# A change to a kernel

A Trainium2 kernel in raw Bass. Each change is traced through the code before it is run; then its result is given, and at the end why.

## The inputs

From the reference program:

~~~python
D_MODEL = 1024
BATCH = 1
SEQ = 256
DEPTH = 2
GRID_W = 64
CTX_LEN = 256
HEAD_DIM = 64
NORM_EPS = 1e-6
POOL_WIDTH = D_MODEL // 4
POOL_WINDOWS = (2, 4, 8, 16)
POOL_GROUP = POOL_WIDTH // 4
GLA_WIDTH = D_MODEL // 4
GLA_DK = 64
GLA_DV = 64
GLA_HEADS = GLA_WIDTH // GLA_DV
GLA_GATE_RANK = 16
GLA_GATE_NORM = 16.0
GLA_CHUNK = 64
ATTN_WIDTH = D_MODEL // 2
ATTN_Q_HEADS = ATTN_WIDTH // HEAD_DIM
ATTN_KV_HEADS = ATTN_Q_HEADS // 4
ATTN_KV_WIDTH = ATTN_KV_HEADS * HEAD_DIM
Q_BLOCK = 128
ROPE_THETA = 10000.0
MLP_HIDDEN = 4 * D_MODEL
IN_SIZES = (POOL_WIDTH,
            GLA_HEADS * GLA_DK, GLA_HEADS * GLA_DK,
            GLA_WIDTH, GLA_WIDTH,
            GLA_GATE_RANK, GLA_GATE_RANK,
            ATTN_WIDTH, ATTN_KV_WIDTH, ATTN_KV_WIDTH)
IN_WIDTH = sum(IN_SIZES)
MIX_WIDTH = POOL_WIDTH + GLA_WIDTH + ATTN_WIDTH
FOX_HEADS = 4
FOX_HEAD_DIM = 64
MOBA_HEADS = 4
MOBA_HEAD_DIM = 64
MOBA_BLOCK = 256
MOBA_TOPK = 3
MOBA_Q_CHUNK = 32
MLA_HEADS = 8
def setup_inputs(seed=0):
    out = dict(first_inputs(seed))
    for name, value in second_inputs(seed + 1).items():
        if name != "x":
            out[name + "_2"] = value
    return out
def setup_inputs(seed=0):
    import zlib
    import numpy as np
    out = dict(_drawn_inputs(seed))
    spreads = {}
    factors = {'g_mix': 3.351,
     's_pool': 3.046,
     'b_gate': 8.0,
     'g_gla': 8.0,
     'g_q': 8.0,
     'g_k': 8.0,
     'g_q_lat_2': 4.394}
    for name, (base, spread) in spreads.items():
        noise = np.random.default_rng([zlib.crc32(name.encode()), seed]).standard_normal(out[name].shape)
        drawn = base * np.exp(spread * noise) if base else spread * noise
        out[name] = __import__('jax').numpy.asarray(drawn.astype(out[name].dtype))
    for name, factor in factors.items():
        out[name] = (out[name] * factor).astype(out[name].dtype)
    return out
~~~

## The kernel

This version passes the check below. Parts that the changes do not touch are left out, as marked.

~~~python
import math
import numpy as np
import concourse.bass as bass
from concourse import mybir
from contextlib import ExitStack
D = 1024
P = 128
KT = D // P
L = 2
S = 256
TS = S // P
MODC = 512
# ... lines 13 to 16 left out
EPS = 1e-6
# ... lines 18 to 50 left out
    key = MODS[12 * i + 2 * part]
# ... lines 52 to 59 left out
    def take(m):
        got = mods[:m]
        del mods[:m]
        return got
# ... lines 64 to 80 left out
PLACE = {key: i for i, key in enumerate(key for key in LOADS if key[0][:3] != "par")}
def landed():
    at, out = [0] * NSLOT, {}
    for key, i in PLACE.items():
# ... lines 85 to 115 left out
def counter():
    seen = {}
    def nth(sem, k=1):
        seen[sem.name] = seen.get(sem.name, 0) + k
        return seen[sem.name]
    return nth
def trunks(nc, a, out):
# ... lines 123 to 128 left out
    with ctx:
        def sb(name, shape):
            return ctx.enter_context(nc.sbuf_tensor(name, shape, f32))
        def sem(name):
            return ctx.enter_context(nc.semaphore(name))
# ... lines 134 to 137 left out
        actT_r = nc.alloc_sbuf_tensor_at("actT_r", [P, KT, 512], f32r, offset=base)
        ring_r = nc.alloc_sbuf_tensor_at("ring_r", [P, NSLOT, SLOT], f32r, offset=base + 4 * KT * 512)
        arena_r = nc.alloc_sbuf_tensor_at("arena_r", [P, ARENA], f32r, offset=base + 4 * (KT * 512 + NSLOT * SLOT))
        X = sb("X", [P, 4, D])
        params = sb("params", [P, 3972])
        GA = sb("GA", [P, 2, D])
# ... lines 144 to 151 left out
        modT = sb("modT", [P, 2, KT, 2])
# ... lines 153 to 161 left out
        ms = sb("ms", [P, 64])
        rs = sb("rs", [P, 64])
        neghalf = sb("neghalf", [P, 64])
        ss = sb("ss", [P, 48])
# ... lines 166 to 214 left out
        act2_lo, act2_lo_r = actT[:, :, S:2 * S], actT_r[:, :, S:2 * S]
        tmpx = params[:, 0:1024].rearrange("p (a n) -> p a n", a=2)
        y2 = params[:, 0:2048].rearrange("p (t n) -> p t n", t=2)
# ... lines 218 to 248 left out
        junk2 = params[:, 2560:3072]
        bank = [ctx.enter_context(nc.psum_tensor(f"bank{i}", [P, 512], f32)) for i in range(5)]
        twin = ctx.enter_context(nc.psum_tensor("twin", [P, 2, 512], f32))
        last_bank = ctx.enter_context(nc.psum_tensor("bank7", [P, 512], f32))
        VB, AB, SB, MB, GB = bank[0:2], (bank[2], bank[4]), (twin[:, 0, :], twin[:, 1, :]), bank[3], [last_bank]
        names = """cons_in slot_read par_in ga_in m_filled t5_stored t5_in out_stored
            v_filled v_emptied a_filled a_emptied s_filled s_emptied g_filled g_emptied v_step a_step
# ... lines 256 to 262 stand in the diff
         x_in, gf_in, x_ready, sq_ready, xn_ready, zlog_ready, la_ready, exps_in, exps_out, qk_ready,
# ... lines 264 to 270 stand in the diff
        def slot(key):
            return ring[:, PLACE[key] % NSLOT, :]
        def normal(n):
            return xn if n <= 2 * L else y2
        def extent(buf, key):
            kind, l, c = key
            k_, n = KT, MODC
# ... lines 278 to 291 left out
        def after(key):
            i = SPLITS.index(key) + 1
            return [] if i == len(SPLITS) or key[0][:2] == "in" and SPLITS[i][0][:3] == "out" else [SPLITS[i]]
# ... lines 295 to 315 left out
        mark = {}
        handed = []
# ... lines 318 to 325 left out
        def _(sp):
            order = list(PLACE)
            def landed(*key):
                sp.wait_ge(slot_in[PLACE[key] % NSLOT], LANDED[key])
            for key in LOADS:
                kind, l, c = key
                if kind == "par1":
                    if l > 0:
                        sp.wait_ge(x_ready, updates(kind, l))
                    sp.dma_start(params[:, 0:p1n], a["par1"][l]).then_inc(par_in, 16)
                    continue
                if kind == "par2a":
                    sp.wait_ge(slot_read, SPLITS.index(("down1", 1, 0) if l == 0 else ("up2", 0, 0)) + 1)
                    sp.dma_start(small2, a["par2"][l, :, PAR2_BIG:p2n]).then_inc(late_in, 16)
                    continue
                if kind == "par2b":
                    sp.wait_ge(x_ready, updates("par2", l))
# ... lines 343 to 387 left out
            sp.wait_ge(x_ready, updates("par2", L))
            sp.dma_start(out[0].rearrange("(t p) d -> p t d", p=P), X[:, 0:2, :]).then_inc(out_stored, 16)
            sp.wait_ge(out_stored, 16)
        @block.tensor
        def _(pe):
# ... lines 393 to 397 left out
            def take(r):
                banks, filled, emptied = rings[r]
                if k[r] >= len(banks):
                    pe.wait_ge(emptied, k[r] - len(banks) + 1)
                k[r] += 1
                return banks[(k[r] - 1) % len(banks)], filled
# ... lines 404 to 406 left out
            def mm(out_, lhsT, rhs, start=True, stop=True, inc=None):
                ins = nc.tensor.matmul(out_, lhsT, rhs, start=start, stop=stop)
                if inc is not None:
                    ins.then_inc(inc, 1)
# ... lines 411 to 413 left out
            def tr(out_, in_, inc=None):
                n = in_.shape[0]
                ins = nc.tensor.transpose(out_, in_, ident[0:n, 0:n])
                if inc is not None:
                    ins.then_inc(inc, 1)
                elif k["unread"]:
                    ins.then_inc(slot_read, 1)
                    k["unread"] -= 1
# ... lines 422 to 429 left out
                    pe.wait_ge(wp_ready, P_SPLITS.index(key) + 1)
                k["open"] = 1
                return upper(key), lower(key)
            def three(out_, lhs, rhs, first, last, inc=None):
# ... lines 434 to 441 stand in the diff
                        k["turned"] -= 1
                    three(out_, lhs(i), rhs(i), i == order[0], i == order[-1], inc if i == order[-1] else None)
            def contract(out_, lhs, rhs, inc, n=KT):
                for i in range(n):
                    mm(out_, lhs(i), rhs(i), i == 0, i == n - 1, inc if i == n - 1 else None)
# ... lines 447 to 462 left out
            def mod_columns(b):
# ... lines 464 to 466 left out
                for j in range(4):
                    mm(bk[:, 32 * j:32 * j + n], part_sums[:, b % 2, j * P:(j + 1) * P], const("each32")[:, 0:n],
                       inc=filled if j == 3 else None)
            def gate(i, part, vec, half):
# ... lines 471 to 473 left out
                mm(bk[:, :], const("each32")[:, one:one + 1].broadcast_to([P, P]), part_sums[:, b % 2, :], inc=filled)
            def gates_of(i):
                return [(vec, half) for half in range(2) for vec in range(vectors(i))]
            def turn(tiles, width, src):
                for ft in range(KT):
                    b, filled = take("va"[ft % 2])
                    for n, t in enumerate(tiles):
                        tr(b[:, n * P:(n + 1) * P], src(ft, t), filled if n == len(tiles) - 1 else None)
            def normed(tiles, n):
# ... lines 483 to 488 stand in the diff
                if j == jobs_until(l, 1):
                    pe.wait_ge(par_in, nth(par_in, 16))
                    done("v", mark["job", l, j - 1][0])
                    done("a", mark["job", l, j - 1][1])
                    b, filled = take("s")
                    for t in range(4):
                        tr(b[0:32, t * P:(t + 1) * P], u[:, t, RF:RF + 32], filled if t == 3 else None)
# ... lines 496 to 501 left out
            def heads(l):
# ... lines 503 to 510 left out
                for g in range(2):
                    b, filled = take("v")
                    for t in range(4):
                        for e in range(2):
                            mm(b[64 * e:64 * e + 64, t * P:(t + 1) * P], u[:, t, AK + 64 * g:AK + 64 * g + 64],
                               ident, inc=filled if t == 3 and e == 1 else None)
                mark["kT", l] = k["v"]
            def decays(l):
                pe.wait_ge(la_ready, nth(la_ready))
                b, filled = take("a")
                for t in range(4):
                    for j in range(4):
                        mm(b[:, 4 * t + j:4 * t + j + 1], la[:, t, j * P:(j + 1) * P], const("up16")[:, P - 1:P],
                           inc=filled if t == 3 and j == 3 else None)
# ... lines 525 to 575 left out
            def gated_values(l, t):
                done("v", mark["St", l])
                pe.wait_ge(AT_ready, nth(AT_ready))
                for par_ in range(2):
                    po = 64 * par_
                    b, filled = take("v")
                    for hp in range(2):
# ... lines 583 to 586 left out
                        for d in dirs:
                            j = 2 * d + hp
                            last = d == dirs[-1]
# ... lines 590 to 604 left out
            def pooled(l):
                n = S if l == L - 1 else 512
                done("a", mark["mT", l])
                for g in range(2):
                    b, filled = take("v")
                    mm(b[:, 0:n], par1("wpool").rearrange("p (g n) -> p g n", g=2)[:, g, :], mT[:, g, 0:n],
                       inc=filled)
# ... lines 612 to 671 left out
            def layer1(l):
# ... lines 673 to 705 left out
                for q in range(4):
# ... lines 707 to 716 left out
                    for half in range(2):
                        w = weights(("down1", l, 2 * q + half))
                        for t in tiles1(l):
                            b, filled = take("v")
                            for i in range(KT):
                                if t == 0 and half == 0:
                                    pe.wait_ge(hid_ready, nth(hid_ready))
                                three(b[:, :], [hid_hi[:, t, i, :], hid_lo_r[:, t, i, :]],
                                      [x[:, i, :] for x in w], i == 0, i == KT - 1, filled if i == KT - 1 else None)
                    if l == 0:
# ... lines 727 to 734 stand in the diff
                        mark["w2"] = weights(("in2", l, c))
# ... lines 736 to 742 stand in the diff
                def turned_heads(src, tok, rows, hp, r):
                    b, filled = take(r)
                    for e in range(2):
                        for t in range(TS):
                            tr(b[0:rows, S * e + t * P:S * e + (t + 1) * P], src(t, 2 * hp + e),
                               filled if e == 1 and t == 1 else None)
                    mark[tok, l, r, hp] = k[r]
                def scores(j):
# ... lines 751 to 756 left out
                    for e, h in enumerate(hs):
                        if kind == "fox":
                            lhs, rhs = qfT[0:66, h, q * P:(q + 1) * P], kfT[0:66, h, 0:n]
                        elif kind == "moba":
                            lhs, rhs = qmT[:, h, q * P:(q + 1) * P], kmT[:, h, 0:n]
                        else:
                            lhs, rhs = qcT[0:96, h, q * P:(q + 1) * P], kcT[0:96, h, 0:n]
                        mm(b[:, n * e:n * e + n], lhs, rhs, inc=filled if h == hs[-1] else None)
                def weights_turned(j):
                    pe.wait_ge(p2_ready, nth(p2_ready))
# ... lines 767 to 779 left out
                def pair_turned(pr):
                    b, filled = take("v")
                    for i in range(2):
                        ft = 2 * pr + i
# ... lines 784 to 787 left out
                def latents_turned(t, r):
                    b, filled = take(r)
                    for i in range(4):
                        mm(b[:, i * P:(i + 1) * P], mix2[:, t, (4 + i) * P:(5 + i) * P], diag2[:, 4 + t, :],
                           inc=filled if i == 3 else None)
# ... lines 793 to 796 left out
                pe.wait_ge(lf_ready, nth(lf_ready))
# ... lines 798 to 801 left out
                pe.wait_ge(lat_ready, nth(lat_ready))
# ... lines 803 to 814 left out
                pe.wait_ge(qa_ready, nth(qa_ready))
# ... lines 816 to 849 left out
                for j in range(AHEAD, len(STEPS2) + AHEAD):
# ... lines 851 to 856 left out
                    if j == AHEAD:
                        pe.wait_ge(heads_ready, nth(heads_ready))
# ... lines 859 to 871 left out
                        latents_turned(0, "v")
                def mixed(t):
                    return lambda i: [x[i // 4][:, i % 4, t * P:(t + 1) * P] for x in (mix_hi2, mix_lo2)]
                gate(L + l, 2, 0, 0)
# ... lines 876 to 881 stand in the diff
                for i in range(4):
                    three(banks[1][0][:, :], mixed(1)(i), [x[:, i, :] for x in w], i == 0, False)
                pe.wait_ge(mixt_ready, nth(mixt_ready))
                latents_turned(1, "a")
                done("a", mark["mix2", l, 3])
                for i in range(4, KT):
                    three(banks[1][0][:, :], mixed(1)(i), [x[:, i, :] for x in w], False, i == KT - 1,
                          banks[1][1] if i == KT - 1 else None)
                gate(L + l, 2, 0, 1)
                w = weights(("out2", l, 1))
# ... lines 892 to 897 stand in the diff
                    for m in range(2):
                        b, filled = take("s")
                        for g in range(2):
                            linear(b[:, S * g:S * (g + 1)],
                                   lambda i: [x[:, i, S * g + m * P:S * g + (m + 1) * P] for x in w],
# ... lines 903 to 908 stand in the diff
                            for i in range(k0, k1):
                                if t == 0 and half == 0:
                                    pe.wait_ge(hid_ready, nth(hid_ready))
                                three(b[:, :], [x[:, i, t * P:(t + 1) * P] for x in (hid2_hi, hid2_lo_r)],
# ... lines 913 to 931 left out
        def _(dve):
# ... lines 933 to 935 left out
            def step(ins, signal=v_step):
                ins.then_inc(signal, 1)
                dve.wait_ge(signal, nth(signal))
            def filled(r="v"):
                banks, s = {"v": (VB, v_filled), "s": (SB, s_filled), "g": (GB, g_filled)}[r]
                n = nth(s)
                dve.wait_ge(s, n)
                return banks[(n - 1) % len(banks)]
            def emptied(ins, r="v"):
                ins.then_inc(v_emptied if r == "v" else s_emptied, 1)
            def tt(o, x, y, op):
                return v.tensor_tensor(o, x, y, op)
            def minus_abs(x):
                return v.scalar_tensor_tensor(out=x, in0=x, scalar=-1.0, in1=x, op0=ALU.mult, op1=ALU.min)
            def power(ins, at, n):
                ins.then_inc(ms_ready, 1)
                handed.append(("power", at, n))
                dve.wait_ge(rstd_ready, nth(rstd_ready))
# ... lines 954 to 968 left out
            def modulate(i, half):
                m = vectors(i) if i != 1 or half else 2
                gain = gcol[:, (0 if i < L else 2) + half, i % L, :]
                shift, scale = [modc[:, b % 2, at:at + 2, :, 0:m].rearrange("p h j v -> p (h j) v")
# ... lines 973 to 982 left out
            def norm_tile(t, n):
                dve.wait_ge(sq_ready, nth(sq_ready))
                rstd([(t, 1, D)])
                step(v.tensor_scalar(normal(n)[:, t, :], X[:, t, :], rs[:, t:t + 1], None, ALU.mult), xn_ready)
            def split(keys):
                for key in keys:
                    if key in P_SPLITS and ("split", key) not in handed:
                        handed.append(("split", key))
                    if key not in V_SPLITS:
                        continue
                    part = slice(0, min(share(key), lower(key).shape[1]))
# ... lines 994 to 1001 stand in the diff
                ks = slice(4 * part, 4 * part + 4)
                step(tt(lower(key)[:, ks], extent(slot(key), key)[:, ks], upper(key)[:, ks].bitcast(f32), ALU.subtract),
                     w_ready if part else v_step)
            def rest(lo, lo_r, hi, signal):
                step(tt(lo_r, lo, hi.bitcast(f32), ALU.subtract), signal)
            def turned(tiles, lo, lo_r):
                n = P * len(tiles)
                for ft in range(KT):
                    if ft % 2 == 0:
                        b = filled()
                        for s in range(len(tiles) // 2):
                            step(v.tensor_scalar(lo[:, ft, S * s:S * s + S], b[:, S * s:S * s + S],
                                                 modT[:, 1, ft, s:s + 1], modT[:, 0, ft, s:s + 1], ALU.mult, ALU.add),
                                 v_emptied if s == len(tiles) // 2 - 1 else v_step)
                        step(v.tensor_copy(actT_r[:, ft, 0:n], lo[:, ft, 0:n]))
# ... lines 1017 to 1022 stand in the diff
                        b = filled()
                        step(v.tensor_copy(lo[:, ft, 0:n], b[:, 0:n]), v_emptied)
                        step(v.tensor_copy(actT_r[:, ft, 0:n], lo[:, ft, 0:n]))
                        rest(lo[:, ft, 0:n], lo_r[:, ft, 0:n], actT_r[:, ft, 0:n], act_ready)
                    else:
                        handed.append(("rest", lo_r[:, ft, 0:n], lo[:, ft, 0:n], actT_r[:, ft, 0:n]))
# ... lines 1029 to 1042 left out
            def ak_sums():
# ... lines 1044 to 1048 left out
                v.tensor_scalar(ms[:, 0:40], ss[:, 0:40], 1.0 / 64, EPS, ALU.mult, ALU.add).then_inc(ms_ready, 1)
# ... lines 1050 to 1064 left out
            def beside_in1(l, j):
# ... lines 1066 to 1082 left out
                if t in tiles1(l):
                    dve.wait_ge(a_emptied, mark["job", l, j - 1][1])
# ... lines 1085 to 1087 left out
                for t in range(4):
                    if j != k_done + 2 + t:
                        continue
                    if t == 0:
                        dve.wait_ge(rstd_ready, nth(rstd_ready))
# ... lines 1093 to 1103 left out
            def decays(l):
                for t in range(4):
                    dve.wait_ge(a_emptied, mark["dec", l] + 1 + t)
# ... lines 1107 to 1109 left out
            def states(l):
                for n, pair in enumerate(STATES):
                    for d, (t, to) in enumerate(pair):
                        b = filled()
                        for hp in range(2):
                            j = 2 * d + hp
                            o = St[:, to, 64 * j:64 * j + 64]
                            part = b[:, 64 * hp:64 * hp + 64]
                            if n == 0:
                                ins = v.tensor_copy(o, part)
                            else:
                                ins = v.scalar_tensor_tensor(out=o, in0=St[:, t, 64 * j:64 * j + 64],
# ... lines 1122 to 1124 left out
            def differences(l, t):
                dve.wait_ge(a_emptied, mark["bT", l, t])
# ... lines 1127 to 1166 left out
            def gated_sums(l):
# ... lines 1168 to 1172 left out
                v.tensor_scalar(ms[:, 0:4 * n], ss[:, 0:4 * n], 1.0 / 64, EPS, ALU.mult, ALU.add).then_inc(ms_ready, 1)
                handed.append(("power", 0, 4 * n))
            def gated_norm(l):
# ... lines 1176 to 1178 left out
                dve.wait_ge(rstd_ready, nth(rstd_ready))
# ... lines 1180 to 1243 left out
            def layer1(l):
# ... lines 1245 to 1281 left out
                for q in range(4):
# ... lines 1283 to 1303 left out
                    for half in range(2):
                        late = after(("down1", l, 2 * q + half))
                        if l > 0:
                            split(late)
                        behind = None
                        if q == 3 and half == 1:
# ... lines 1310 to 1315 stand in the diff
                step(v.scalar_tensor_tensor(out=X[:, t, :], in0=X[:, t, :], scalar=rs[:, t:t + 1], in1=gf,
                                            op0=ALU.mult, op1=ALU.mult), x_ready)
                norm_tile(t, 2 * L)
# ... lines 1319 to 1355 stand in the diff
                dve.wait_ge(a_emptied, mark["in2", l, 0, 1])
                dve.wait_ge(late_in, 16 * (l + 1))
                step(tt(lft[:, :, :], lat[:, :, FL:LAT], bc(par2("b_forget"), 1, 2), ALU.add))
                step(v.tensor_scalar(lf[:, :, :], lft[:, :, :], 0.0, None, ALU.min))
                step(minus_abs(lft[:, :, :]), fneg_ready)
                for t in range(TS):
                    squares(SP[:, 0, 0:256], lat[:, t, CQ:CKV], t)
                    squares(SP[:, 1, 0:128], lat[:, t, CKV:KR], 2 + t)
                step(v.tensor_scalar(ms[:, 0:2], ss[:, 0:2], 1.0 / 256, EPS, ALU.mult, ALU.add))
                v.tensor_scalar(ms[:, 2:4], ss[:, 2:4], 1.0 / 128, EPS, ALU.mult, ALU.add).then_inc(ms_ready, 1)
                handed.append(("power", 0, 4))
                dve.wait_ge(rstd_ready, nth(rstd_ready))
# ... lines 1368 to 1374 left out
                dve.wait_ge(flog_ready, nth(flog_ready))
# ... lines 1376 to 1410 left out
                def largest(j):
# ... lines 1412 to 1419 left out
                    else:
                        for e, h in enumerate(hs):
                            mask = t5[:, h, :] if kind == "moba" else const("causal")
                            step(v.tensor_tensor_reduce(out=SP[:, j % 2, S * e:S * e + S], in0=b[:, S * e:S * e + S],
                                                        in1=mask, scale=1.0, scalar=-3.0e38, op0=ALU.add, op1=ALU.max,
                                                        accum_out=mx[:, at + e:at + e + 1]),
# ... lines 1426 to 1437 left out
                def group_scales(at, n):
                    dve.wait_ge(rstd_ready, nth(rstd_ready))
# ... lines 1440 to 1442 left out
                def mean_squares(at, n, width):
                    v.tensor_scalar(ms[:, at:at + n], ss[:, at:at + n], 1.0 / width, EPS, ALU.mult, ALU.add)\
                     .then_inc(ms_ready, 1)
# ... lines 1446 to 1451 left out
                def rest_latents(t, b, signal):
                    dve.wait_ge(mixh_ready, nth(mixh_ready))
# ... lines 1454 to 1474 left out
                dve.wait_ge(a_emptied, mark["kv", l])
# ... lines 1476 to 1480 left out
                for j in range(AHEAD, len(STEPS2) + AHEAD):
# ... lines 1482 to 1489 left out
                    if j == 10:
                        dve.wait_ge(gsq_ready, nth(gsq_ready, 4))
# ... lines 1492 to 1494 left out
                    if j == 12:
                        mod_columns(L + l + 1)
                        modulate(L + l, 1)
                        dve.wait_ge(gsq_ready, nth(gsq_ready))
                        mean_squares(4, 1, 512)
                    if j == 13:
                        group_scales(4, 1)
                        for pr in range(2):
                            b = filled()
                            dve.wait_ge(mixh_ready, nth(mixh_ready))
                            for i in range(2):
                                step(rest2(2 * pr + i, slice(0, S), b[:, S * i:S * i + S]),
                                     v_emptied if i == 1 else v_step)
                    if j == 14:
                        rest_latents(0, filled(), v_emptied)
                        nth(v_emptied)
                squares(sq2, mix2[:, 1, 512:1024], 5)
                mean_squares(5, 1, 512)
# ... lines 1513 to 1520 stand in the diff
                    dve.wait_ge(sg_ready, nth(sg_ready))
                    b = filled("s")
                    g = sg2[:, m % 2, :]
                    step(v.scalar_tensor_tensor(out=g, in0=g, scalar=1.0, in1=b[:, 0:S], op0=ALU.add, op1=ALU.mult))
                    step(v.scalar_tensor_tensor(out=hid2_lo[:, m, :], in0=g, scalar=0.5, in1=b[:, S:512],
                                                op0=ALU.mult, op1=ALU.mult), s_emptied)
                    step(v.tensor_copy(hid2_hi[:, m, :], hid2_lo[:, m, :]))
                    rest(hid2_lo[:, m, :], hid2_lo_r[:, m, :], hid2_hi[:, m, :], hid_ready)
# ... lines 1529 to 1535 stand in the diff
            step(v.tensor_copy(t5col, bc(t5tab, 2, P)))
            dve.wait_ge(cexp_ready, 1)
            step(v.tensor_scalar(csig[:, :], csig[:, :], 1.0, None, ALU.add))
            step(v.reciprocal(csig[:, :], csig[:, :]))
# ... lines 1540 to 1554 left out
        def _(act):
            nth = counter()
            at1 = {}
            def step(ins, signal=a_step):
                ins.then_inc(signal, 1)
                act.wait_ge(signal, nth(signal))
            def filled(r="a"):
                banks, s = (AB, a_filled) if r == "a" else (SB, s_filled)
                n = nth(s)
                act.wait_ge(s, n)
                return banks[(n - 1) % len(banks)]
            def f(o, x, func, **kw):
                return nc.scalar.activation(o, x, func, **kw)
            def sums(b):
                act.wait_ge(m_filled, MODS.index(batch(b)[-1]) + 1)
                step(f(part_sums[:, b % 2, :], MB[:, :], ACT.Copy), sums_ready)
            def gate_loads(n):
                i, part = n // 2, n % 2
                bias = a["b_mod"] if i < L else a["b_ada_2"]
                bias = bias[i % L:i % L + 1, 3 * D * part + 2 * D:3 * D * part + 3 * D]
                act.dma_start(GA[:, 0, :], bias.partition_broadcast(P)).then_inc(ga_in, 16)
                if i < L:
                    src = bias
# ... lines 1578 to 1593 stand in the diff
                n = P * len(tiles)
                for ft in range(1, KT, 2):
                    b = filled()
                    for s in range(len(tiles) // 2):
                        last = s == len(tiles) // 2 - 1
                        step(f(lo[:, ft, S * s:S * s + S], b[:, S * s:S * s + S], ACT.Identity,
                               scale=modT[:, 1, ft, s:s + 1], bias=modT[:, 0, ft, s:s + 1]),
                             a_emptied if last else a_step)
                    step(f(actT_r[:, ft, 0:n], lo[:, ft, 0:n], ACT.Copy), acth_ready)
            def split(keys):
                for key in keys:
                    slot_wait(act, key)
                    i = SPLITS.index(key)
                    if i >= 2:
                        act.wait_ge(slot_read, i - 1)
                    if key[0] == "out1" and key[2] == 1:
                        act.wait_ge(w_ready, V_SPLITS.index(SPLITS[i - 1]) + 1)
                    step(f(upper(key), extent(slot(key), key), ACT.Copy), whi_ready)
            def split_part(key, part):
                slot_wait(act, key)
                act.wait_ge(slot_read, SPLITS.index(key) - 1)
                ks = slice(4 * part, 4 * part + 4)
                step(f(upper(key)[:, ks], extent(slot(key), key)[:, ks], ACT.Copy), whi_ready if part else half_ready)
# ... lines 1617 to 1666 left out
            def attend(l):
# ... lines 1668 to 1674 left out
                if i < len(pairs):
                    k0 = pairs[i][2]
                    act.wait_ge(nm_ready, nth(nm_ready))
                    for e in range(2):
                        at = 2 * (i % 4) + e
                        step(f(Pr[:, e, 0:512 - k0], twin[:, e, 0:512 - k0], ACT.Exp, bias=nm[:, e:e + 1],
                               scale=0.125, accum_out=rsum[:, at:at + 1]), s_emptied)
# ... lines 1682 to 1706 left out
            def layer1(l):
# ... lines 1708 to 1729 left out
                act.wait_ge(v_filled, mark["pv1", l])
# ... lines 1731 to 1738 left out
                for q in range(4):
                    for c in (2 * q, 2 * q + 1):
                        split(after(("up1", l, c)))
                        for m in (1, 3):
                            i = 4 * (c % 2) + m
                            b = filled()
                            low = hid_lo[:, tiles, i, :]
                            step(f(low, b[:, 0:n].rearrange("p (t n) -> p t n", n=P), ACT.Relu), a_emptied)
                            step(f(low, low, ACT.Square))
                            step(f(hid_hi[:, tiles, i, :], low, ACT.Copy), hsq_ready)
# ... lines 1749 to 1755 stand in the diff
                split(after(("in2", l, 1)))
                act.wait_ge(fneg_ready, nth(fneg_ready))
                softplus(lft[:, :, :], flog_ready)
                b = filled()
                step(f(qa[:, 4:8, 0:64], b[:, 0:256].rearrange("p (h c) -> p h c", h=4), ACT.Copy, scale=0.125))
                step(f(ka[:, 4:8, 0:64], b[:, 256:512].rearrange("p (h c) -> p h c", h=4), ACT.Copy), a_emptied)
                split(after(("in2", l, 2)))
# ... lines 1763 to 1779 left out
                def high_latents(t, b):
                    for i in range(4):
                        step(f(mix_hi2[1][:, i, t * P:(t + 1) * P], b[:, i * P:(i + 1) * P], ACT.Copy,
                               scale=ggcol[:, l, 4 + i:5 + i]), mixh_ready if i == 3 else a_step)
# ... lines 1784 to 1802 left out
                for j in range(AHEAD, len(STEPS2) + AHEAD):
# ... lines 1804 to 1812 left out
                    if j == 9:
                        act.wait_ge(v_emptied, mark["pv2", l, 5])
# ... lines 1815 to 1818 left out
                    if j == 11:
                        act.wait_ge(v_emptied, mark["pv2", l, 7])
                        step(f(sq2a, mix2[:, 0, 512:1024], ACT.Square, accum_out=ss[:, 4:5]), gsq_ready)
                        sums(L + l + 1)
                    if j == 13:
                        for pr in range(2):
                            n = mark["mix2", l, pr]
                            act.wait_ge(v_filled, n)
                            for i in range(2):
                                step(f(mix_hi2[0][:, 2 * pr + i, :], VB[(n - 1) % 2][:, S * i:S * i + S], ACT.Copy,
                                       scale=ggcol[:, l, 2 * pr + i:2 * pr + i + 1]), mixh_ready if i else a_step)
                    if j == 14:
                        n = mark["mix2", l, 2]
                        act.wait_ge(v_filled, n)
# ... lines 1833 to 1839 stand in the diff
                for m in range(F2 // P):
                    if m % 2 == 0:
                        split(after(("up2", l, m // 2)))
                    b = filled("s")
# ... lines 1844 to 1849 stand in the diff
            act.dma_start(t5hot, a["t5hot"]).then_inc(cons_in, 16)
            act.dma_start(X[:, 0:2, :], a["x"][0].rearrange("(t p) d -> p t d", p=P)).then_inc(x_in, 16)
            act.dma_start(X[:, 2:4, :], a["ctx"][0].rearrange("(t p) d -> p t d", p=P)).then_inc(x_in, 16)
            act.wait_ge(cons_in, 16 * NCONS)
            step(f(csig[:, :], cols[:, 0:24], ACT.Exp, scale=-1.0), cexp_ready)
# ... lines 1855 to 1861 left out
        def _(pool):
# ... lines 1863 to 1866 left out
            for kind, *what in handed:
                if kind == "power":
                    at, n = what
                    pool.wait_ge(ms_ready, nth(ms_ready))
                    nc.gpsimd.tensor_tensor(rs[:, at:at + n], ms[:, at:at + n], neghalf[:, at:at + n], ALU.pow)\
                      .then_inc(rstd_ready, 1)
                elif kind == "t5":
                    pool.wait_ge(v_emptied, 4)
# ... lines 1875 to 1884 left out
                else:
                    key = what[0]
                    pool.wait_ge(whi_ready, SPLITS.index(key) + 1)
                    part = slice(share(key), KT)
                    nc.gpsimd.tensor_tensor(lower(key)[:, part], extent(slot(key), key)[:, part],
                                            upper(key)[:, part].bitcast(f32), ALU.subtract).then_inc(wp_ready, 1)
# ... lines 1891 to 1985 left out
~~~

## The check

Each version is built for the chip and then run in the instruction-level simulator with its race detector on. The run must end, and the outputs must be finite and agree with the reference within bounds. A version can fail by a data race, a semaphore race, a deadlock, NaN or inf, wrong values, a read of memory that it has not written, or a refusal by the build. The simulator fills memory that was never written with NaN and refuses most reads of bytes that still belong to an earlier tile.

## Change 1, to the kernel above

~~~diff
--- before.py
+++ after.py
@@ -256,7 +256,7 @@
             gla_ready ms_ready rstd_ready pool_ready cexp_ready cT_ready sums_ready modT_ready
             x_in gf_in x_ready sq_ready xn_ready zlog_ready la_ready exps_in exps_out qk_ready
             ke_ready AT_ready gexp_ready aq_ready nm_ready mixt_ready hid_ready hsq_ready whi_ready w_ready wp_ready acth_ready act_ready actp_ready
-            fneg_ready flog_ready lf_ready qa_ready lat_ready heads_ready p2_ready sg_ready mixh_ready late_in half_ready gsq_ready""".split()
+            fneg_ready flog_ready lf_ready qa_ready lat_ready heads_ready p2_ready sg_ready mixh_ready late_in half_ready gsq_ready high_ready""".split()
         (cons_in, slot_read, par_in, ga_in, m_filled, t5_stored, t5_in, out_stored,
          v_filled, v_emptied, a_filled, a_emptied, s_filled, s_emptied, g_filled, g_emptied, v_step, a_step,
          gla_ready, ms_ready, rstd_ready, pool_ready, cexp_ready, cT_ready, sums_ready, modT_ready,
@@ -264,7 +264,7 @@
          ke_ready, AT_ready, gexp_ready, aq_ready, nm_ready, mixt_ready, hid_ready, hsq_ready,
          whi_ready, w_ready, wp_ready, acth_ready, act_ready, actp_ready,
          fneg_ready, flog_ready, lf_ready, qa_ready, lat_ready, heads_ready,
-         p2_ready, sg_ready, mixh_ready, late_in, half_ready, gsq_ready) = [sem(n) for n in names]
+         p2_ready, sg_ready, mixh_ready, late_in, half_ready, gsq_ready, high_ready) = [sem(n) for n in names]
         slot_in = [sem(f"slot_in{i}") for i in range(NSLOT)]
         p1at, p1n = offsets(PAR1)
         p2at, p2n = offsets(PAR2)
@@ -434,8 +434,12 @@
                 mm(out_, lhs[0], rhs[0], first, False)
                 mm(out_, lhs[0], rhs[1], False, False)
                 mm(out_, lhs[1], rhs[0], False, last, inc)
-            def linear(out_, lhs, rhs, inc, order=range(KT)):
+            def linear(out_, lhs, rhs, inc, order=range(KT), turned=False, between=None):
                 for i in order:
+                    if between and i == 4:
+                        between()
+                    if turned and i in (0, 4):
+                        pe.wait_ge(act_ready, nth(act_ready))
                     if k["turned"]:
                         who = actp_ready if i % 2 else act_ready
                         pe.wait_ge(who, nth(who))
@@ -483,6 +487,12 @@
                 pe.wait_ge(xn_ready, nth(xn_ready, len(tiles)))
                 turn(tiles, 512, lambda ft, t: normal(n)[:, t, ft * P:(ft + 1) * P])
                 k["turned"] = KT
+            def turn2(t, n, banks):
+                pe.wait_ge(xn_ready, nth(xn_ready))
+                for g, (b, filled) in enumerate(banks):
+                    for i in range(4):
+                        ft = 4 * g + i
+                        tr(b[:, i * P:(i + 1) * P], normal(n)[:, t, ft * P:(ft + 1) * P], filled if i == 3 else None)
             def done(r, n):
                 pe.wait_ge(rings[r][2], n)
             def beside_in1(l, j):
@@ -727,8 +737,9 @@
                         fill()
                 through()
             def layer2(l):
+                turn2(0, 2 * (L + l), [take("v"), take("a")])
                 fill()
-                normed([0, 1], 2 * (L + l))
+                later = [take("v"), take("a")]
                 def project(c, t):
                     c0, c1 = CH2[c]
                     if t == 0:
@@ -736,7 +747,8 @@
                     w = mark["w2"]
                     b, filled = take("va"[t])
                     linear(b[:, 0:c1 - c0], lambda i: [x[:, i, t * P:(t + 1) * P] for x in (actT_r, act2_lo_r)],
-                           lambda i: [x[:, i, :] for x in w], filled)
+                           lambda i: [x[:, i, :] for x in w], filled, turned=c == 0,
+                           between=(lambda: turn2(1, 2 * (L + l), later)) if c + t == 0 else None)
                     mark["in2", l, c, t] = k["va"[t]]
                     if t == TS - 1:
                         through()
@@ -876,6 +888,7 @@
                 done("v", mark["mix2", l, 2])
                 w = weights(("out2", l, 0))
                 banks = [take("v") for t in range(TS)]
+                mark["y", l, 0] = k["v"]
                 for i in range(KT):
                     three(banks[0][0][:, :], mixed(0)(i), [x[:, i, :] for x in w], i == 0, i == KT - 1,
                           banks[0][1] if i == KT - 1 else None)
@@ -892,6 +905,7 @@
                 for t in range(TS):
                     b, filled = take("v")
                     linear(b[:, :], mixed(t), lambda i: [x[:, i, :] for x in w], filled)
+                mark["y", l, 1] = k["v"]
                 normed([0, 1], 2 * (L + l) + 1)
                 for c in range(F2 // 256):
                     w = weights(("up2", l, c))
@@ -903,6 +917,7 @@
                                    lambda i: [x[:, i, 0:S] for x in (actT_r, act2_lo_r)], filled if g == 1 else None)
                 for half in range(2):
                     banks = [take("v") for t in range(TS)]
+                    mark["y", l, 2 + half] = k["v"]
                     for c, (k0, k1) in enumerate(HC2):
                         w = weights(("down2", l, 3 * half + c))
                         for t, (b, filled) in enumerate(banks):
@@ -994,8 +1009,8 @@
                     dve.wait_ge(whi_ready, SPLITS.index(key) + 1)
                     step(tt(lower(key)[:, part], extent(slot(key), key)[:, part], upper(key)[:, part].bitcast(f32),
                             ALU.subtract), w_ready)
-            def split_part(key, part):
-                if part:
+            def split_part(key, part, parted=True):
+                if part or not parted:
                     dve.wait_ge(whi_ready, SPLITS.index(key) + 1)
                 else:
                     dve.wait_ge(half_ready, nth(half_ready))
@@ -1017,6 +1032,16 @@
                         rest(lo[:, ft, 0:n], lo_r[:, ft, 0:n], actT_r[:, ft, 0:n], act_ready)
                     else:
                         handed.append(("rest", lo_r[:, ft, 0:n], lo[:, ft, 0:n], actT_r[:, ft, 0:n]))
+            def turned2(t):
+                c = slice(t * P, (t + 1) * P)
+                b = filled()
+                for ft in range(4):
+                    step(v.tensor_scalar(act2_lo[:, ft, c], b[:, ft * P:(ft + 1) * P], modT[:, 1, ft, 0:1],
+                                         modT[:, 0, ft, 0:1], ALU.mult, ALU.add), v_emptied if ft == 3 else v_step)
+                step(v.tensor_copy(actT_r[:, 0:4, c], act2_lo[:, 0:4, c]))
+                rest(act2_lo[:, 0:4, c], act2_lo_r[:, 0:4, c], actT_r[:, 0:4, c], act_ready)
+                dve.wait_ge(high_ready, nth(high_ready))
+                rest(act2_lo[:, 4:8, c], act2_lo_r[:, 4:8, c], actT_r[:, 4:8, c], act_ready)
             def turned_mix(fts, n, lo, lo_r):
                 for i, ft in enumerate(fts):
                     if i % 2 == 0:
@@ -1310,6 +1335,8 @@
                             behind = (lambda t: norm_tile(t, 2 * l + 2)) if l < L - 1 else last_norm
                         residual1(tiles1(l), half, gates, behind, late if l == 0 else None)
             def last_norm(t):
+                if t == 1:
+                    turned2(0)
                 dve.wait_ge(sq_ready, nth(sq_ready))
                 rstd([(t, 1, D)])
                 dve.wait_ge(gf_in, 16)
@@ -1319,37 +1346,57 @@
             def squares(o, src, at):
                 step(v.tensor_tensor_reduce(out=o, in0=src, in1=src, scale=1.0, scalar=0.0, op0=ALU.mult,
                                             op1=ALU.add, accum_out=ss[:, at:at + 1]))
-            def residual2(keys, behind):
+            def residual2(keys, late, n):
                 dve.wait_ge(ga_in, nth(ga_in, 32))
+                def scaled(t, half):
+                    c = slice(half * MODC, (half + 1) * MODC)
+                    b = filled()
+                    mean = ms[:, t:t + 1]
+                    dve.wait_ge(gsq_ready, nth(gsq_ready))
+                    if half == 0:
+                        step(v.tensor_scalar(mean, ss[:, t:t + 1], 1.0 / D, EPS, ALU.mult, ALU.add))
+                    else:
+                        v.scalar_tensor_tensor(out=mean, in0=ss[:, 2 + t:3 + t], scalar=1.0 / D, in1=mean,
+                                               op0=ALU.mult, op1=ALU.add).then_inc(ms_ready, 1)
+                        handed.append(("power", t, 1))
+                    step(tt(y2[:, t, c], b[:, :], GA[:, 0, c], ALU.mult), v_emptied)
+                def added(t):
+                    dve.wait_ge(rstd_ready, nth(rstd_ready))
+                    step(v.scalar_tensor_tensor(out=X[:, t, :], in0=y2[:, t, :], scalar=rs[:, t:t + 1],
+                                                in1=X[:, t, :], op0=ALU.mult, op1=ALU.add), x_ready)
                 for half in range(2):
                     c = slice(half * MODC, (half + 1) * MODC)
                     for key in keys[half]:
-                        split(after(key))
+                        if key != keys[1][-1] or n % 2:
+                            split(after(key))
                         if key == keys[half][0]:
                             gate(0, half)
                             step(tt(GA[:, 0, c], GA[:, 0, c], post[:, c], ALU.mult))
+                    if half and n % 2 == 0:
+                        scaled(0, 1)
+                        added(0)
+                        if n:
+                            norm_tile(0, n)
+                        scaled(1, 1)
+                        added(1)
+                        if n:
+                            split_part(late, 0, False)
+                            turned2(0)
+                            norm_tile(1, n)
+                            split_part(late, 1, False)
+                            turned2(1)
+                        continue
                     for t in range(TS):
-                        b = filled()
-                        y = y2[:, t, c]
-                        step(v.tensor_copy(y, b[:, :]), v_emptied)
-                        squares(junk2, y, t)
-                        mean = ms[:, t:t + 1]
-                        if half == 0:
-                            step(v.tensor_scalar(mean, ss[:, t:t + 1], 1.0 / D, EPS, ALU.mult, ALU.add))
-                            step(tt(y, y, GA[:, 0, c], ALU.mult))
-                        else:
-                            v.scalar_tensor_tensor(out=mean, in0=ss[:, t:t + 1], scalar=1.0 / D, in1=mean,
-                                                   op0=ALU.mult, op1=ALU.add).then_inc(ms_ready, 1)
-                            handed.append(("power", t, 1))
-                            step(tt(y, y, GA[:, 0, c], ALU.mult))
-                for t in range(TS):
-                    dve.wait_ge(rstd_ready, nth(rstd_ready))
-                    step(v.scalar_tensor_tensor(out=X[:, t, :], in0=y2[:, t, :], scalar=rs[:, t:t + 1],
-                                                in1=X[:, t, :], op0=ALU.mult, op1=ALU.add), x_ready)
-                for t in range(TS):
-                    behind(t)
+                        scaled(t, half)
+                if n % 2 == 1:
+                    for t in range(TS):
+                        added(t)
+                    for t in range(TS):
+                        norm_tile(t, n)
+                    turned([0, 1], act2_lo, act2_lo_r)
             def layer2(l):
-                turned([0, 1], act2_lo, act2_lo_r)
+                if l == 0:
+                    turned2(1)
                 split(after(("in2", l, 0)))
                 b = filled()
                 step(v.tensor_copy(lat[:, 0, :], b[:, 0:LAT]), v_emptied)
@@ -1513,8 +1560,7 @@
                 group_scales(5, 1)
                 dve.wait_ge(a_filled, mark["mix2", l, 3])
                 rest_latents(1, AB[(mark["mix2", l, 3] - 1) % 2], a_emptied)
-                residual2([[("out2", l, 0)], [("out2", l, 1)]], lambda t: norm_tile(t, 2 * (L + l) + 1))
-                turned([0, 1], act2_lo, act2_lo_r)
+                residual2([[("out2", l, 0)], [("out2", l, 1)]], None, 2 * (L + l) + 1)
                 for m in range(F2 // P):
                     if m % 2 == 0:
                         split(after(("up2", l, m // 2)))
@@ -1529,7 +1575,7 @@
                     if m == 1 and l < L - 1:
                         modulate(L + l + 1, 0)
                 residual2([[("down2", l, 3 * half + c) for c in range(3)] for half in range(2)],
-                          lambda t: norm_tile(t, 2 * (L + l) + 2) if l < L - 1 else None)
+                          ("in2", l + 1, 0) if l < L - 1 else None, 2 * (L + l) + 2 if l < L - 1 else 0)
             step(v.memset(ss[:, :], 0.0))
             step(v.memset(cpad[:, :, :, :], 0.0))
             dve.wait_ge(cons_in, 16 * NCONS)
@@ -1578,16 +1624,28 @@
                 else:
                     src = a["g_mix_post_2" if part == 0 else "g_ffn_post_2"][i - L:i - L + 1, :]
                 act.dma_start(GA[:, 1, :], src.partition_broadcast(P)).then_inc(ga_in, 16)
-            def squared(tiles, n):
+            def squared(tiles, n, times=1, last=True):
                 for t in tiles:
-                    for _ in range(2 if n == 2 * L else 1):
+                    for _ in range(times):
                         if n:
                             act.wait_ge(x_ready, nth(x_ready))
                         step(f(normal(n)[:, t, :], X[:, t, :], ACT.Square, accum_out=ss[:, t:t + 1]), sq_ready)
-                if n not in (0, 2):
+                if n not in (0, 2) and tiles[-1] in (1, 3) and last:
                     gate_loads(n)
-            def normed(tiles, n):
-                if n:
+            def squares2(l, stage, half, t):
+                n = mark["y", l, 2 * stage + half] - 2
+                act.wait_ge(v_filled, n + t + 1)
+                step(f(junk2, VB[(n + t) % 2][:, :], ACT.Square, accum_out=ss[:, 2 * half + t:2 * half + t + 1]),
+                     gsq_ready)
+            def turned2(t):
+                c = slice(t * P, (t + 1) * P)
+                b = filled()
+                for i in range(4):
+                    step(f(act2_lo[:, 4 + i, c], b[:, i * P:(i + 1) * P], ACT.Identity, scale=modT[:, 1, 4 + i, 0:1],
+                           bias=modT[:, 0, 4 + i, 0:1]), a_emptied if i == 3 else a_step)
+                step(f(actT_r[:, 4:8, c], act2_lo[:, 4:8, c], ACT.Copy), high_ready)
+            def normed(tiles, n, squares=True):
+                if n and squares:
                     squared(tiles, n)
                 act.wait_ge(modT_ready, nth(modT_ready))
                 lo = act_lo if n < 2 * L else act2_lo
@@ -1749,7 +1807,18 @@
                     for half in range(2):
                         split(after(("down1", l, 2 * q + half)))
             def layer2(l):
-                normed([0, 1], 2 * (L + l))
+                n = 2 * (L + l)
+                if l == 0:
+                    squared([0], n, 2)
+                    squared([1], n, 1, False)
+                    act.wait_ge(modT_ready, nth(modT_ready))
+                    turned2(0)
+                    squared([1], n, 1)
+                else:
+                    act.wait_ge(modT_ready, nth(modT_ready))
+                    turned2(0)
+                    squared([1], n)
+                turned2(1)
                 split(after(("in2", l, 0)))
                 b = filled()
                 step(f(lat[:, 1, :], b[:, 0:LAT], ACT.Copy), a_emptied)
@@ -1833,7 +1902,11 @@
                         high_latents(0, VB[(n - 1) % 2])
                 split(after(("out2", l, 0)))
                 high_latents(1, filled())
+                for t in range(TS):
+                    squares2(l, 0, 0, t)
                 split(after(("out2", l, 1)))
+                for t in range(TS):
+                    squares2(l, 0, 1, t)
                 nth(s_filled, len(STEPS2))
                 nth(a_emptied)
                 normed([0, 1], 2 * (L + l) + 1)
@@ -1844,6 +1917,11 @@
                     step(f(sg2[:, m % 2, :], b[:, 0:S], ACT.Tanh, scale=0.5), sg_ready)
                 for c in range(2 * len(HC2)):
                     split(after(("down2", l, c)))
+                    if c % 3 == 2:
+                        squares2(l, 1, c // 3, 0)
+                        if c == 5 and l < L - 1:
+                            squared([0], 2 * (L + l) + 2)
+                        squares2(l, 1, c // 3, 1)
             act.dma_start(cons[:, :], a["cons"]).then_inc(cons_in, 16)
             act.dma_start(cols[:, :], a["cols"]).then_inc(cons_in, 16)
             act.dma_start(t5tab, a["t5_table_2"]).then_inc(cons_in, 16)
~~~

### Trace

1. Hunks.
 - `high_ready` is added to both name lists.
 - PE `linear` gains `turned` and `between`.
 - PE `turn2` transposes four blocks into each of one V and one A bank.
 - PE `layer2` takes banks early and calls `turn2(1)` inside the first projection.
 - `mark["y", ...]` records V-ring counts.
 - DVE `split_part` gains `parted`. DVE `turned2` covers `act2_lo`, `actT_r` and `act2_lo_r` by token tile.
 - `last_norm(1)` begins with `turned2(0)`.
 - `residual2` takes its square sums from ACT through `gsq_ready` and is reordered for even `n`.
 - ACT gains `times`/`last`, `squares2`, `turned2`, a new `layer2` head, and squares calls beside out2 and down2.

2. Names. The tuple and the `names` string both gain `high_ready` last, so the unpacking matches. The increment is ACT's `f(actT_r[:, 4:8, c], ...)`. The wait is DVE's `dve.wait_ge(high_ready, nth(high_ready))`. Each layer gives two, for tiles 0 and 1, so the counts are 1..4 on both sides.

3. PE rings at layer2. Let V have K takes before.
 - `turn2(0)` takes K+1, which needs `v_emptied` K-1. `later` takes K+2, which needs K. `project(0,0)` takes K+3, which needs K+1, released by `turned2(0)`.
 - Does the early take of `later` scramble fill order? PE fills in the order turn2(0), turn2(1) (at `i == 4`), then the projection's last matmul. Counts K+1, K+2, K+3 match DVE's `turned2(0)`, `turned2(1)`, `lat` copy. The A ring matches ACT in the same way.
 - The open group sits in the bank of K+1 and the transposes go to the bank of K+2. The Trainium skill's PSUM page limits the `first_mm` clear to one bank, so the partial sums survive.

4. `act_ready`. `linear` waits at i=0 and i=4 for both t when c=0, four waits in all. `turned2` emits two per tile, four in all. Blocks 0..3 come from the first `rest`, blocks 4..7 from the second, after `high_ready`. `k["turned"]` is zero because the old eight-step drain belongs to `normed`, which layer2's head no longer calls. Counts agree.

5. Layer 0 handshake. The old `squared` order for n=4 is tile 0 twice, then tile 1 twice, each behind one `x_ready`. For the passing code that implies DVE order: residual 0, gain 0, residual 1, gain 1.
 - ACT now runs sq1, sq2, sq3 (tile 1, `last=False`), modT, `turned2(0)`, sq4.
 - DVE runs sq1, gain, sq2, xn 1, residual 1 (x_ready 3), `turned2(0)`, sq3, gain (x_ready 4), sq4, xn 2.
 - Can `turned2(0)` stick? PE's transposes need xn 1 and V and A banks already evacuated; ACT needs only x_ready 3 and modT. Neither needs xn 2. PE's `turn2(1)` comes after act_ready 1, which `turned2(0)` emits. It closes. The body of `residual1` and of `fill()` is left out.

6. Middle trip, l=0 down2, n=6.
 - Half 0: ACT at c=2 squares both tiles; DVE runs `scaled(0,0)`, `scaled(1,0)`.
 - Half 1: ACT at c=5 does `squares2` tile 0, `squared([0], 6)`, `squares2` tile 1. DVE does `scaled(0,1)`, `added(0)` (x_ready), `norm_tile(0)` (sq_ready), `scaled(1,1)`, `added(1)`. Order matches with no cycle.
 - `squared([0])` does not load gates, since `tiles[-1]` is 0, so GA stays intact for `scaled(1,1)`. `squared([1], 6)` waits for the second x_ready, behind the last GA read, then calls `gate_loads(6)`.
 - Gate loads are 4, 5, 6, 7, one each; DVE waits 32 per residual. They agree.

7. Last trip, l=1, n=0. `scaled`, `added` twice, no norms, no `squared`; two x_ready remain for the output DMA. The skipped `after(("down2", 1, 5))` loses nothing if that is the last split, as `i == len(SPLITS)` provides for.

8. PSUM sharing in `squares2`. Mark minus 2 is n; it waits `v_filled` n+t+1 and reads `VB[(n+t)%2]`, the same bank that DVE's `(count-1)%2` gives. Do ACT and DVE read it together? DVE's only bank read, `tt(y2..., b[:, :], ...)`, follows `wait_ge(gsq_ready)`, so no collision. PE reuse waits for `v_emptied` from that same `tt`.

9. `gsq_ready` counts: 4 (ACT at j=9, DVE at j=10), 1 (ACT at j=11, DVE at j=12), then 4 for out2 and 4 for down2, on both engines. Only ACT increments, and each step waits on itself. The `squares(sq2...)` for column 5 stays on DVE.

10. Scratch. ACT now writes `junk2`, params 2560:3072. Could DVE still use it under `squares2(l,0,0,0)`? `high_latents(1)` stands in front on ACT, and its bank depends on the scales made after `squares(sq2,...)`. `rest_latents(1)` can run beside it, but its output feeds PE's tile 1 matmuls, which the older junk write for tile 0 could already meet. Its unseen operands are left out; nothing printed puts them there. The sums that `squares2` writes in `ss` columns 0..3 are read by DVE only behind `gsq_ready`, and column 0 is reused only after `added(0)`.

11. y2 as norm output, n=6. `norm_tile(0)` writes `y2[:,0]` after `added(0)` reads it; `scaled(1,1)` writes only `y2[:,1]`. ACT's square scratch in `y2[:,1]` waits for the second x_ready. The half-1 mean goes to GpSimd with `ms_ready`, and `handed` keeps the matching order (0, norm 0, 1, norm 1). Values: the sum of squares over both halves is taken before the GA product, as before.

12. `split_part(late, ...)` for `("in2",1,0)`. ACT's full `split` after c=5 gives `whi_ready`, so `not parted` waits correctly. Part 1 gives one `w_ready`, before `turned2(1)`, and PE's `weights` needs only that before `turn2(1)`; no cycle. Would GpSimd have owed a share? Bypassing `split` drops a `handed` entry if the key is in `P_SPLITS`. Those lists are left out, so this is undecided; the explicit skip writes all KT columns in two halves.

13. Overwrites. `turned2` writes `actT_r` only after PE's transposes, which come behind all older matmuls; the Trainium skill states that matmuls complete in program order. Tile 1 columns are disjoint from those `linear(0,0)` reads. DVE's last `rest` reads ACT's 4:8 blocks behind `high_ready`. Within `layer2`, modT is rewritten only at j=12 or m=1, after use.

14. Weighing. No fault is established. The riskiest new access is ACT's PSUM read in `squares2`, closed by `dve.wait_ge(gsq_ready, nth(gsq_ready))` before the DVE read and release. The residue is the unseen `P_SPLITS` membership, which would hang PE, and the unseen `residual1`. The forecast is a pass.

Verdict before the run: it passes the check (chance of passing: 82 in 100).

### Result

The version passed the check. It also gave the right result on a Trainium2 chip.

## Why change 1 passed

A near version deadlocked:

~~~text
DeadlockException: Deadlock detected!
simulate(): machine quiescent with 20 timeline(s) still parked — deadlock:
  core 0 I-13126: parked on SemWait { wait: SyncWait { sync_type: semaphore, id: 162, ant_name: Some("high_ready"), wait_mode: sem_ge_imm, wait_value: Some(1), wait_reg: None }, receive_overhead_ns: 7 }
  core 0 I-15880: parked on SemWait { wait: SyncWait { sync_type: semaphore, id: 128, ant_name: Some("x_ready"), wait_mode: sem_ge_imm, wait_value: Some(14), wait_reg: None }, receive_overhead_ns: 8 }
[cut]
~~~

From that version to this one (the hunks that bear on the fault; 3 others are left out):

~~~diff
--- before.py
+++ after.py
@@ -1625,11 +1625,11 @@
                     src = a["g_mix_post_2" if part == 0 else "g_ffn_post_2"][i - L:i - L + 1, :]
                 act.dma_start(GA[:, 1, :], src.partition_broadcast(P)).then_inc(ga_in, 16)
-            def squared(tiles, n):
+            def squared(tiles, n, times=1, last=True):
                 for t in tiles:
-                    for _ in range(2 if n == 2 * L else 1):
+                    for _ in range(times):
                         if n:
                             act.wait_ge(x_ready, nth(x_ready))
                         step(f(normal(n)[:, t, :], X[:, t, :], ACT.Square, accum_out=ss[:, t:t + 1]), sq_ready)
-                if n not in (0, 2) and tiles[-1] in (1, 3):
+                if n not in (0, 2) and tiles[-1] in (1, 3) and last:
                     gate_loads(n)
             def squares2(l, stage, half, t):
@@ -1810,8 +1810,9 @@
                 n = 2 * (L + l)
                 if l == 0:
-                    squared([0], n)
-                    squared([1], n)
+                    squared([0], n, 2)
+                    squared([1], n, 1, False)
                     act.wait_ge(modT_ready, nth(modT_ready))
                     turned2(0)
+                    squared([1], n, 1)
                 else:
                     act.wait_ge(modT_ready, nth(modT_ready))
~~~

The tightest spot is layer 0's hand-off between DVE and ACT. `last_norm(1)` starts with `turned2(0)`, which waits for `high_ready`. Tile 1's second square needs the `x_ready` that `last_norm(1)` emits afterwards. `squared([1], n, 1, False)` leaves that second square until after ACT's `turned2(0)`, so `high_ready` can rise.

The near version used `range(2 if n == 2 * L else 1)`, so ACT did both tile 1 squares before `turned2(0)`. The message fits: DVE likely parked on `high_ready` 1, ACT on `x_ready` 14. Fourteen is 4 + 4 + 2 + 4 `x_ready` waits, if `tiles1(1)` holds two tiles, which is left out. The rule comes from the code: each side waits for an increment placed after the other side's wait.

The PE lines close another risk. V has two banks, and consumers choose by fill count. Had `project(0,0)` taken V count K+2 before `turn2(1)` took K+3, the transposes would still have filled first, and DVE would have read the open projection's bank. `later` keeps take order equal to fill order. The near version's PE lines are not printed, and the printed message does not show such a fault.

The trace in hindsight. The forecast was right. Step 5 decided it: three squares, `turned2(0)`, then the fourth square, against `last_norm`'s order. Step 3 closed the other real risk by recounting K+1, K+2, K+3. Step 14 names `squares2` as riskiest, while the near run points to step 5's hand-off. Steps 5, 7, 10, 12 and 13 rested partly on left-out lines: `residual1`, `fill()`, the end of `SPLITS`, the latents' operands, `P_SPLITS`, and other `modulate` calls. The pass settles those doubts for the simulator, including the feared PE hang, and the chip run gave the right result as well.

To carry over. When a conversion is moved between two norms of one engine, list the partner engine's waits in order and check that none before its reply needs an increment placed after the moved wait. When a nested job fills a bank first, check that take order equals fill order, because readers pick the bank by fill count.
